# A change to a kernel

A Trainium2 kernel in raw Bass. Each change is traced through the code before it is run; then its result is given, and at the end why.

## The inputs

From the reference program:

~~~python
D_MODEL = 1024
BATCH = 1
SEQ = 512
DEPTH = 2
N_A = DEPTH // 2
N_B = DEPTH - N_A
N_VRES = max(N_A - 1, 0)
HEAD_DIM = 64
N_HEADS = D_MODEL // HEAD_DIM
D_FF = 4 * D_MODEL
DECAY_LORA = 64
AAA_LORA = 64
MV_LORA = 32
GATE_LORA = 160
Q_BLOCK = 128
N_MOD = 6
NORM_EPS = 1e-6
GN_EPS = 64e-5
L2_EPS = 1e-12
DEPTH_2 = 1
DN_HEADS = 8
DN_HEAD_DIM = 128
DN_WIDTH = DN_HEADS * DN_HEAD_DIM
CONV_K = 5
CHUNK = 64
MLA_HEADS = 8
Q_LORA = 512
KV_LORA = 256
NOPE_DIM = 128
ROPE_DIM = 64
V_DIM = 128
QK_DIM = NOPE_DIM + ROPE_DIM
MLA_WIDTH = MLA_HEADS * V_DIM
ROPE_THETA = 10000.0
N_EXPERTS = 16
CAPACITY_FACTOR = 2
D_EXPERT = 1024
N_BRANCHES = 2
EPS = 1e-6
IN_SPLITS = (3 * DN_WIDTH,
             DN_WIDTH,
             2 * DN_HEADS,
             2 * DN_HEADS,
             Q_LORA,
             KV_LORA,
             ROPE_DIM,
             N_BRANCHES * D_MODEL)
N_IN = sum(IN_SPLITS)
_drawn_inputs = setup_inputs
def setup_inputs(seed=0):
    out = dict(first_inputs(seed))
    for name, value in second_inputs(seed + 1).items():
        if name != "x":
            out[name + "_2"] = value
    return out
def setup_inputs(seed=0):
    import zlib
    import numpy as np
    out = dict(_drawn_inputs(seed))
    spreads = {}
    factors = {'rw_w1': 8.0,
     'rw_w2': 8.0,
     'rw_kk': 5.01,
     'rw_ka': 4.448,
     'rw_lnw': 4.926,
     'rw_lnb': 8.0,
     'kv_norm_g': 8.0,
     'kv_mod_b': 8.0,
     'kv_kg': 8.0,
     'fx_qg': 8.0,
     'final_g': 2.766,
     'b_mod_2': 3.941,
     'g_mix_2': 5.59,
     'a_log_2': 2.767,
     'dn_o_gain_2': 7.481,
     'q_gain_2': 8.0,
     'w_uq_2': 4.487,
     'kv_gain_2': 8.0,
     'g_ffn_2': 4.936}
    for name, (base, spread) in spreads.items():
        noise = np.random.default_rng([zlib.crc32(name.encode()), seed]).standard_normal(out[name].shape)
        drawn = base * np.exp(spread * noise) if base else spread * noise
        out[name] = __import__('jax').numpy.asarray(drawn.astype(out[name].dtype))
    for name, factor in factors.items():
        out[name] = (out[name] * factor).astype(out[name].dtype)
    return out
~~~

## The kernel

This version passes the check below. Parts that the changes do not touch are left out, as marked.

~~~python
import numpy as np
from contextlib import ExitStack
import concourse.bass as bass
from concourse import mybir
F32 = mybir.dt.float32
I32 = mybir.dt.int32
ALU = mybir.AluOpType
ACT = mybir.ActivationFunctionType
AX = mybir.AxisListType.X
P = 128
T = 512
D = 1024
KT = 8
EXPM05 = float(np.exp(-0.5))
MUL, ADD, SUB = ALU.mult, ALU.add, ALU.subtract
COPY, SQUARE, EXP, LN = ACT.Copy, ACT.Square, ACT.Exp, ACT.Ln
# ... lines 17 to 25 left out
        assert self.known or key not in self.at, key
# ... lines 27 to 33 left out
        key = key if isinstance(key, tuple) else (key,)
# ... lines 35 to 40 left out
class Engine:
    def __init__(self, e):
        self.e, self.passed = e, {}
    def wait_ge(self, sem, value):
        if value > self.passed.get(id(sem), 0):
            self.passed[id(sem)] = value
            self.e.wait_ge(sem, value)
    def tt(self, o, x, y, op):
        return self.e.tensor_tensor(o, x, y, op)
    def ts(self, o, x, s1, s2, op0, op1):
        return self.e.tensor_scalar(o, x, s1, s2, op0, op1) if op1 is not None else self.e.tensor_scalar(o, x, s1, None, op0)
    def stt(self, o, x, s, y, op0, op1, **kw):
        return self.e.scalar_tensor_tensor(out=o, in0=x, scalar=s, in1=y, op0=op0, op1=op1, **kw)
    def mm(self, o, l, r, start, stop):
        return self.e.matmul(o, l, r, start=start, stop=stop, skip_group_check=True)
    def tr(self, o, i, ident):
        return self.e.transpose(o, i, ident)
    def act(self, o, i, func, scale=1.0, bias=0.0, accum=None):
        if accum is not None:
            return self.e.activation(o, i, func, bias=bias, scale=scale, accum_out=accum)
        return self.e.activation(o, i, func, bias=bias, scale=scale)
    def ln_exp(self):
        self.e.preload_act_table_set("natural_log_exp_and_others")
    def dma(self, o, i):
        return self.e.dma_start(o, i)
def woven(*streams):
    live = list(streams)
    while live:
        for s in list(live):
            if next(s, StopIteration) is StopIteration:
                live.remove(s)
def run(stream):
    for _ in stream:
        pass
def chain(*streams):
    for s in streams:
        yield from s
def idle(n):
    for _ in range(n):
        yield
# ... lines 81 to 93 left out
def consts():
# ... lines 95 to 110 left out
    half = np.zeros((128, 1024))
# ... lines 112 to 121 left out
    both = lambda lower, upper: np.where(up, upper, lower)
    out["d_incl"] = (i // 64 == j // 64) & both(j <= i, j >= i)
    out["d_low"], out["d_high"] = np.broadcast_to(j < 64, (128, 128)), np.broadcast_to(j >= 64, (128, 128))
    out["d_tri"] = np.concatenate([both(jj <= ii, jj >= ii), -1.0 * both(jj < ii, jj > ii)], axis=1)
    out["d_neg"] = np.concatenate([np.where(both(jj <= ii, jj >= ii), 0.0, -1e30), np.zeros((128, 64))], axis=1)
    above0 = (jj == ii) | ((jj // 2 == ii // 2) & (jj > ii))
    out["d_eye"] = np.concatenate([jj == ii, both(below0, above0)], axis=1)
    turned = [np.tile(m[:64].T, (2, 1)) for m in lev64]
    for n in range(0, 6, 2):
        out[f"d_lev{n}"] = np.concatenate([both(lev64[q], turned[q]) for q in (n, n + 1)], axis=1)
# ... lines 132 to 137 left out
    return {n: k for k, n in enumerate(names)}, arr, half[:16].astype(np.float32)
# ... lines 139 to 149 left out
        before, self.held[k] = self.held[k], key
        self.count[k] += 16 * parts
        self.at[key] = (k, self.count[k])
        return k, before
    def __getitem__(self, key):
        return self.at.get(key, (0, 0))
def rows128(w):
    return w.rearrange("(k p) n -> p k n", p=P)
def program(nc, a, out):
    ctx = ExitStack()
    with ctx:
        def sb(name, cols, dt=F32):
            return ctx.enter_context(nc.sbuf_tensor(name, [P, cols], dt))
        def new_sem(name):
# ... lines 164 to 170 stand in the diff
        BK = [ctx.enter_context(nc.psum_tensor(f"bank{i}", [P, 512], F32)) for i in range(8)]
        X = sb("X", 4096)
        H = sb("H", 4096)
        W = sb("W", NS * 2048)
        NCON = CON["r_mask"] * 128
        con = sb("con", NCON)
        cols = sb("cols", NCOL)
        mods = sb("mods", 48 * 3 + 16 + 64)
        ARENA = 28608
        A = sb("A", ARENA)
        SM = sb("SM", 3072)
        cact = sb("cact", 32)
        xpark = nc.dram_tensor("xpark", (P, 4096), F32, kind="Internal").ap()
        def kt(v, k=KT):
            return v.rearrange("p (k t) -> p k t", k=k)
        x3, h3 = kt(X[:, :]), kt(H[:, :])
        def C(name, n=128):
            k = CON[name] * 128
            return con[:, k:k + n]
        def col(name, k=0, n=1):
            o, w = COL[name]
            return cols[:, o + k:o + k + n]
        class Carve:
            def __init__(self, at=0):
                self.at = at
            def __call__(self, n):
                self.at += n
                assert self.at <= ARENA, self.at
                return A[:, self.at - n:self.at]
# ... lines 200 to 204 left out
        def load(sp, key, *parts):
# ... lines 206 to 210 left out
            for off, rows, shape, src in parts:
                sp.dma(wv(k, off, rows, shape), src).then_inc(ring.sems[k], 16)
# ... lines 213 to 217 left out
        def sp_start(sp):
            sp.dma(con[:, :], a["const"][:, 0:NCON]).then_inc(s_in, 16)
            sp.dma(cols[:, :], a["cols"]).then_inc(s_in, 16)
            sp.dma(xtok, a["x"].rearrange("(t p) d -> p t d", p=P)).then_inc(s_x, 16)
        def pe_start(pe):
            pe.wait_ge(s_in, 32)
            pe.wait_ge(s_x, 16)
# ... lines 225 to 230 left out
        def ac_start(ac):
            ac.wait_ge(s_in, 32)
            for k in range(KT):
                ac.wait_ge(s_pe, npe["x", k])
                ac.act(x3[:, k, :], BK[k % 4][:, :], COPY).then_inc(s_ac, nac("x", k))
            ac.act(cact[:, 16:24], col("c", 0, 8), ACT.Sigmoid).then_inc(s_ac, nac("sig", 0))
            ac.act(cact[:, 24:32], col("c_2", 0, 8), ACT.Sigmoid).then_inc(s_ac, nac("sig", 1))
        def dv_start(dv):
            dv.wait_ge(s_in, 32)
            for i, name in enumerate(("c", "c_2")):
                dv.wait_ge(s_ac, nac["sig", i])
                dv.tt(cact[:, 8 * i:8 * i + 8], col(name, 0, 8), cact[:, 16 + 8 * i:24 + 8 * i], MUL).then_inc(s_dv, ndv("c", i))
        def sp_mod(sp, key, w, n, on_pe=()):
# ... lines 244 to 251 left out
        def dv_mod(dv, key, o, n, cc, bias, bc, on_pe=()):
# ... lines 253 to 275 left out
            dv.tt(o, BK[bc][:, 0:n // 128], bias, ADD).then_inc(s_dv, ndv("mod", key))
            yield
        def pe_mod(pe, key, n, cc, bc, on_pe=(), after=None):
# ... lines 279 to 310 left out
        def ac_mod(ac, key, on_pe):
            for i, g in enumerate(on_pe):
# ... lines 313 to 315 left out
                ac.act(rowp[0:1, :], BK[4 + g % 2][0:1, :], COPY).then_inc(s_ac, nac("rowp", key, g))
# ... lines 317 to 327 left out
        EPS = mods[:, 223:224]
        def ac_squares(ac, key, k):
# ... lines 330 to 332 left out
            ac.act(SQA if k == 0 else sqb[:, (k % 2) * 512:(k % 2) * 512 + 512], x3[:, k, :], SQUARE).then_inc(s_ac, nac("sq", key, k))
# ... lines 334 to 338 left out
        def pe_squares(pe, key, b):
# ... lines 340 to 342 left out
            pe.mm(BK[b][:, :], C("ones"), sqb[:, 512:1024], False, True).then_inc(s_pe, npe("ss", key))
        def ac_rstd(ac, key, b):
            ac.ln_exp()
            ac.wait_ge(s_pe, npe["ss", key])
            ac.act(rstd, BK[b][:, :], LN, scale=1.0 / D, bias=EPS).then_inc(s_ac, nac())
            ac.wait_ge(s_ac, nac.n)
            ac.act(rstd, rstd, EXP, scale=-0.5).then_inc(s_ac, nac("rstd", key))
# ... lines 350 to 357 left out
        def ac_ss(ac, key, src, nk, o):
            for k in range(0, nk, 2):
# ... lines 360 to 362 left out
                ac.act(sqb[:, 0:512], src[:, k, :], SQUARE).then_inc(s_ac, nac("sq", key, k))
            ac.ln_exp()
            ac.wait_ge(s_dv, ndv["var", key])
            ac.act(o, o, LN).then_inc(s_ac, nac())
            ac.wait_ge(s_ac, nac.n)
            ac.act(o, o, EXP, scale=-0.5).then_inc(s_ac, nac("rstd", key))
# ... lines 369 to 381 left out
        def ac_normed(ac, key, o3, gain, sh):
            for k in range(KT):
                ac.wait_ge(s_dv, ndv["nx", key, k])
                ac.act(o3[:, k, :], o3[:, k, :], ACT.Identity, scale=gain[:, k:k + 1], bias=sh[:, k:k + 1]).then_inc(s_ac, nac("nm", key, k))
# ... lines 386 to 390 left out
        def dv_norm(dv, key, g, sc):
            dv_gain(dv, gs, g, sc)
            dv.wait_ge(s_ac, nac["rstd", key])
            for k in range(KT):
                dv.tt(h3[:, k, :], x3[:, k, :], rstd, MUL).then_inc(s_dv, ndv("nx", key, k))
        def sp_proj(sp, key, w, nk, n, width=256):
            for n0 in range(0, n, width):
                wd = min(width, n - n0)
                load(sp, ("pj", key, n0), (0, (0, P), (nk, wd), rows128(w[:, n0:n0 + wd])))
                for c in range(0, wd, 128):
                    yield
        def pe_proj(pe, key, src3, nk, n, banks, emptied, normed=None, width=256):
            j = 0
            for n0 in range(0, n, width):
                wd = min(width, n - n0)
                lk = ("pj", key, n0)
                k, there = ring[lk]
                pe.wait_ge(ring.sems[k], there)
                v = wv(k, 0, (0, P), (nk, wd))
                for c in range(0, wd, 128):
                    cw = min(128, wd - c)
                    b = banks[j % len(banks)]
                    if j >= len(banks):
                        pe.wait_ge(*emptied(j - len(banks)))
                    for kk in range(nk):
                        if j == 0 and normed is not None:
                            pe.wait_ge(s_ac, nac["nm", normed, kk])
                        m = pe.mm(BK[b][0:cw, :], v[:, kk, c:c + cw], src3[:, kk, :], kk == 0, kk == nk - 1)
                    if c + 128 >= wd:
                        npe.mark_next("free", *lk)
                    m.then_inc(s_pe, npe("pj", key, j))
                    j += 1
                    yield
        def dv_residual(dv, key, gate, n=KT):
            for j in range(n):
                dv.wait_ge(s_pe, npe["pj", key, j])
                dv.stt(x3[:, j, :], BK[j % 2][:, :], gate[:, j:j + 1], x3[:, j, :], MUL, ADD).then_inc(s_dv, ndv("res", key, j))
        cv = Carve()
# ... lines 429 to 507 left out
        cv = Carve(3 * 4096 + 512 + 1024)
# ... lines 509 to 522 left out
        half = [slice(0, 64), slice(64, 128)]
# ... lines 524 to 647 left out
                dv.e.tensor_tensor_scan(Lb[:, s], C("ones", 64), Lw[:, s], 0.0, ADD, ADD).then_inc(s_dv, ndv())
# ... lines 649 to 819 left out
                dv.e.tensor_copy(TT, bank8(x)).then_inc(s_dv, ndv("tt", ct, lev))
# ... lines 821 to 866 left out
        def ac_chain(ac, ct):
            for c in range(8):
                ac.wait_ge(s_pe, npe["xs", ct, c])
                ac.act(XS, BK[6][:, 0:64], COPY).then_inc(s_ac, nac("xs", ct, c))
# ... lines 871 to 876 left out
                ac.act(UU, BK[6][:, 64:128], COPY).then_inc(s_ac, nac("uu", ct, c))
# ... lines 878 to 901 left out
        def pe_post(pe, ct, left):
# ... lines 903 to 906 left out
            pe.mm(BK[3][:, :], C("blk"), Yb, True, True).then_inc(s_pe, npe("mean", ct))
# ... lines 908 to 911 left out
            pe.mm(BK[3][:, :], C("blk"), t2, True, True).then_inc(s_pe, npe("yvar", ct))
# ... lines 913 to 922 left out
        def ac_post(ac, ct):
# ... lines 924 to 926 left out
            ac.act(Yb, BK[7][:, :], COPY).then_inc(s_ac, nac("y", ct))
            yield from idle(4)
            ac.wait_ge(s_dv, ndv["yc", ct])
            ac.act(t2, Yb, SQUARE).then_inc(s_ac, nac("ysq", ct))
# ... lines 931 to 933 left out
            ac.act(t2, t2, LN).then_inc(s_ac, nac())
            ac.wait_ge(s_ac, nac.n)
            ac.act(t2, t2, EXP, scale=-0.5).then_inc(s_ac, nac("yr", ct))
            yield from idle(3)
            ac.wait_ge(s_dv, ndv["yn", ct])
            ac.act(Yb, Yb, ACT.Identity, scale=col("rw_lnw", ct), bias=col("rw_lnb", ct)).then_inc(s_ac, nac("yl", ct))
            yield from idle(13)
        def dv_post(dv, ct):
            yield from idle(3)
            dv.wait_ge(s_pe, npe["mean", ct])
            dv.stt(Yb, BK[3][:, :], -1.0 / 64, Yb, MUL, ADD).then_inc(s_dv, ndv("yc", ct))
# ... lines 945 to 962 left out
        def sp_rwkv(sp):
# ... lines 964 to 970 left out
            sp.wait_ge(s_dv, ndv["bo", 7])
            sp.dma(X[:, :], xpark).then_inc(s_park, 16)
# ... lines 973 to 982 left out
        def gp_rwkv(gp):
            gp.e.memset(EPS, 1e-6).then_inc(s_gp, ngp("eps"))
# ... lines 985 to 987 left out
        def dv_rwkv(dv):
# ... lines 989 to 994 left out
            dv.wait_ge(s_park, 32)
# ... lines 996 to 1002 left out
        def sp_mlp(sp, l, *streams):
            def both():
# ... lines 1005 to 1010 left out
        def pe_mlp(pe, l, *streams):
            pe_squares(pe, "mlp" + l, 7)
            def both():
                yield from pe_proj(pe, "up" + l, h3, KT, 4096, (0, 1, 2, 3), lambda j: (s_ac, nac["up", l, j]), normed="mlp" + l)
                for g in range(4):
                    bs = ((0, 1), (2, 3))[g % 2]
                    for kg in range(4):
                        lk = ("dn", l, g, kg)
# ... lines 1019 to 1021 left out
                        for c in range(2):
                            if kg == 0 and g >= 2:
                                pe.wait_ge(s_dv, ndv["res", "dn" + l, 2 * g - 4 + c])
                            elif kg == 0:
                                pe.wait_ge(s_ac, nac["up", l, 28 + 2 * g + c])
                            for kk in range(8):
                                if g == 0 and c == 0:
                                    pe.wait_ge(s_gp, ngp["sq", l, kg * 8 + kk])
                                m = pe.mm(BK[bs[c]][:, :], v[:, kk, c * 128:c * 128 + 128], hid[:, kg * 8 + kk, :],
# ... lines 1031 to 1033 left out
                            m.then_inc(s_pe, npe("dn", l, g, kg, c))
                        yield
            woven(both(), *streams)
        def ac_mlp(ac, l, sh):
            ac_norm(ac, "mlp" + l, sh)
            for j in range(32):
                ac.wait_ge(s_pe, npe["pj", "up" + l, j])
# ... lines 1041 to 1046 left out
        def dv_mlp(dv, l, g, mod, *streams):
            dv_norm(dv, "mlp" + l, g, mod[:, 32:40])
            dv.ts(g1, mod[:, 40:48], 1.0, None, ADD, None).then_inc(s_dv, ndv("g1", "mlp" + l))
            dv.wait_ge(s_dv, ndv.n)
            def both():
                yield from idle(32)
                for g_ in range(4):
                    yield from idle(4)
                    for c in range(2):
                        j = 2 * g_ + c
                        dv.wait_ge(s_pe, npe["dn", l, g_, 3, c])
                        m = dv.stt(x3[:, j, :], BK[((0, 1), (2, 3))[g_ % 2][c]][:, :], g1[:, j:j + 1], x3[:, j, :], MUL, ADD)
# ... lines 1059 to 1076 stand in the diff
        def sp_tok(sp, key, w, n):
            for n0 in range(0, n, 512):
                for hf in range(2):
                    load(sp, ("tk", key, n0, hf), (0, (0, P), (4, 512), rows128(w[hf * 512:hf * 512 + 512, n0:n0 + 512])))
        def pe_tok(pe, key, src3, n, banks, emptied):
            i = 0
            for n0 in range(0, n, 512):
                sl = [ring["tk", key, n0, hf] for hf in range(2)]
                for t in range(4):
                    if i >= len(banks):
                        pe.wait_ge(*emptied(i - len(banks)))
                    for k in range(8):
                        s, there = sl[k // 4]
                        pe.wait_ge(ring.sems[s], there)
                        m = pe.mm(BK[banks[t % len(banks)]][:, :], src3[:, k, t * 128:t * 128 + 128], wv(s, 0, (0, P), (4, 512))[:, k % 4, :], k == 0, k == 7)
# ... lines 1092 to 1095 left out
                    i += 1
        def sp_small(sp, key, w, n):
            load(sp, ("sm", key), (0, (0, P), (8, n), rows128(w)))
        def pe_small(pe, key, n, b):
            k, there = ring["sm", key]
            pe.wait_ge(ring.sems[k], there)
            v = wv(k, 0, (0, P), (8, n))
            for t in range(4):
                for kk in range(8):
                    m = pe.mm(BK[b][:, t * n:t * n + n], h3[:, kk, t * 128:t * 128 + 128], v[:, kk, :], kk == 0, kk == 7)
            npe.mark_next("free", "sm", key)
# ... lines 1107 to 1178 stand in the diff
            ac.wait_ge(s_dv, ndv["fa"])
            ac.act(FE, FA, ACT.Abs).then_inc(s_ac, nac())
            ac.wait_ge(s_ac, nac.n)
# ... lines 1182 to 1202 stand in the diff
            dv.wait_ge(s_dv, ndv.n)
# ... lines 1204 to 1312 stand in the diff
        step8 = lambda v: v.rearrange("p (s h) -> p s h", s=8)
        BE, GG2, GCs, EG, NEG, EKS, BEK, TA, TB = [step8(cv(64)) for _ in range(9)]
        EGL = [step8(cv(64)) for _ in range(2)]
        win = a["w_in_2"]
        ea = mods[:, 185:201]
        QKs = [pair8(cv(1024)) for _ in range(3)]
        DNRs = [pair8(cv(1024)) for _ in range(2)]
        tok8 = lambda v: v.rearrange("p (s d) -> p s d", s=8)
        VTs, KTs, OOs = [[tok8(cv(1024)) for _ in range(2)] for _ in range(3)]
        DTTs = [c8(cv(512)) for _ in range(2)]
        DT, DA = c8(cv(512)), c8(cv(512))
# ... lines 1324 to 1326 left out
        RWs = [[cv(512) for _ in range(3)] for _ in range(2)]
        SSs = [[cv(128) for _ in range(2)] for _ in range(2)]
        XS2, U2 = cv(128), cv(128)
        PB = SM[:, 0:516]
        RF = Carve(ARENA - 2560)
        R1_, SQG = RF(512), RF(512)
        sq2 = [RF(512) for _ in range(2)]
        V2_ = RF(512)
        ggs = mods[:, 209:217]
        cw = col("conv_w_2", 0, 120).rearrange("p (c j) -> p c j", c=24)
        def dcon(name, off=0, rows=slice(0, P)):
            k = CON[name] * 128 + off
            return con[rows, k:k + 64]
        def dover8(name, off=0):
            return dcon(name, off).unsqueeze(1).broadcast_to([P, 8, 64])
# ... lines 1342 to 1345 left out
        def pe_gates(pe):
            pe_squares(pe, "final1", 7)
            pe.wait_ge(s_gp, ngp["sumg", 6])
            pe.mm(BK[5][:, :], C("ones"), SQG, True, False)
            pe.wait_ge(s_ac, nac["sqg", 7])
            pe.mm(BK[5][:, :], C("ones"), sq2[1], False, True).then_inc(s_pe, npe("ssg"))
            for kk in range(8):
                pe.wait_ge(s_ac, nac["nm", "mix2", kk])
            k, there = ring["sm", "ba"]
# ... lines 1355 to 1363 left out
            m.then_inc(s_pe, npe("sm", "ba"))
# ... lines 1365 to 1369 left out
        def ac_gates(ac):
            for k in range(KT):
# ... lines 1372 to 1374 left out
                ac.act(SQG if k == 0 else sq2[k % 2], x3[:, k, :], SQUARE, scale=col("final_g", k)).then_inc(s_ac, nac("sqg", k))
            ac.ln_exp()
            ac.wait_ge(s_pe, npe["ss", "final1"])
            ac.act(R1_, BK[7][:, :], LN, scale=1.0 / D, bias=EPS).then_inc(s_ac, nac())
            ac.wait_ge(s_ac, nac.n)
            ac.act(rstd, R1_, EXP, scale=-1.0).then_inc(s_ac, nac("inv1"))
            ac.wait_ge(s_ac, nac.n)
            ac.act(R1_, R1_, EXP, scale=-0.5).then_inc(s_ac, nac("r1"))
            ac.wait_ge(s_dv, ndv["v2"])
            ac.act(V2_, V2_, LN, bias=EPS).then_inc(s_ac, nac())
            ac.wait_ge(s_ac, nac.n)
            ac.act(V2_, V2_, EXP, scale=-0.5).then_inc(s_ac, nac("r2"))
            for k in range(KT):
                ac.wait_ge(s_dv, ndv["nx", "mix2", k])
                ac.act(h3[:, k, :], h3[:, k, :], ACT.Identity, bias=mod2[:, k:k + 1]).then_inc(s_ac, nac("nm", "mix2", k))
            ba = BK[4][:, 0:128].rearrange("p (s i h) -> p s i h", s=8, i=2)
            ac.act(ea, col("a_log_2", 0, 16), EXP).then_inc(s_ac, nac("ea"))
# ... lines 1392 to 1394 left out
            ac.act(TB, TB, EXP, scale=-1.0).then_inc(s_ac, nac())
            ac.wait_ge(s_ac, nac.n)
            ac.act(TB, TB, LN, bias=1.0).then_inc(s_ac, nac("tb"))
            ac.wait_ge(s_pe, npe["gc"])
            gc = BK[5][:, 0:256].rearrange("p (n s h) -> p n s h", n=4, s=8)
            ac.act(GCs, gc[:, 0, :, :], COPY).then_inc(s_ac, nac("gcs"))
            for n in range(2):
                ac.act(EGL[n], gc[:, 2 + n, :, :], EXP).then_inc(s_ac, nac() if n == 0 else nac("egl"))
            ac.wait_ge(s_dv, ndv["eks"])
            ac.act(EKS, EKS, EXP).then_inc(s_ac, nac("eks"))
            ac.wait_ge(s_ac, nac["gcs"])
            ac.act(EG, GCs, EXP).then_inc(s_ac, nac("eg"))
            ac.act(BE, ba[:, :, 0, :], ACT.Sigmoid).then_inc(s_ac, nac("be"))
        def dv_gates(dv):
            dv_gain(dv, ggs, col("g_mix_2", 0, 8), mod2[:, 8:16])
            dv.wait_ge(s_dv, ndv.n)
            dv.tt(ggs, ggs, col("final_g", 0, 8), MUL).then_inc(s_dv, ndv())
            dv.wait_ge(s_ac, nac["inv1"])
            dv.wait_ge(s_pe, npe["ssg"])
            dv.stt(V2_, BK[5][:, :], 1.0 / D, rstd, MUL, MUL).then_inc(s_dv, ndv("v2"))
# ... lines 1415 to 1418 left out
            for k in range(KT):
                dv.stt(h3[:, k, :], x3[:, k, :], ggs[:, k:k + 1], rstd, MUL, MUL).then_inc(s_dv, ndv("nx", "mix2", k))
            ba = BK[4][:, 0:128].rearrange("p (s i h) -> p s i h", s=8, i=2)
            dv.wait_ge(s_pe, npe["sm", "ba"])
            per_half = lambda v, n, h: v[h, 8 * n:8 * n + 8].unsqueeze(1).broadcast_to([64, 8, 8])
            for n, h in enumerate(half):
                dv.tt(TA[h, :, :], ba[h, :, 1, :], per_half(col("dt_bias_2", 0, 16), n, h), ADD).then_inc(s_dv, ndv() if n == 0 else ndv("ta"))
            dv.wait_ge(s_ac, nac["tb"])
            dv.wait_ge(s_dv, ndv.n)
            dv.stt(TA, TA, 0.0, TB, ALU.max, ADD).then_inc(s_dv, ndv())
            dv.wait_ge(s_dv, ndv.n)
            for n, h in enumerate(half):
                dv.stt(GG2[h, :, :], TA[h, :, :], -1.0, per_half(ea, n, h), MUL, MUL).then_inc(s_dv, ndv() if n == 0 else ndv("gg"))
            dv.wait_ge(s_ac, nac["egl"])
            dv.tt(EKS, BK[5][:, 64:128].rearrange("p (s h) -> p s h", s=8), GCs, SUB).then_inc(s_dv, ndv("eks"))
# ... lines 1434 to 1436 left out
        def gp_gates(gp):
# ... lines 1438 to 1446 left out
            for k in range(KT):
# ... lines 1448 to 1450 left out
                gp.ts(x3[:, k, :], x3[:, k, :], col("final_g", k), None, MUL, None).then_inc(s_gp, ngp("xf", k))
# ... lines 1452 to 1469 left out
        def ac_dfetch(ac, hd):
            for i in range(3):
# ... lines 1472 to 1479 left out
                ac.act(PB[:, 2:514], BK[0][:, :], COPY).then_inc(s_ac, nac("dq", hd, i))
# ... lines 1481 to 1500 left out
        def pe_dprep(pe, hd, left):
            RW = RWs[hd % 2]
            yield from idle(3)
            pe.wait_ge(s_gp, ngp["dg", hd])
            pe.wait_ge(*left[1])
            pe.mm(BK[1][:, :], C("blk"), DG_, True, True).then_inc(s_pe, npe("dg", hd))
# ... lines 1507 to 1510 left out
            pe.mm(BK[2][:, :], C("ones"), RW[0], True, True).then_inc(s_pe, npe("dss", hd, 0))
# ... lines 1512 to 1515 left out
            pe.mm(BK[1][:, :], C("ones"), RW[1], True, True).then_inc(s_pe, npe("dss", hd, 1))
            left[1] = (s_dv, ndv["dvar", hd, 1])
            yield from idle(27)
        def gp_dprep(gp, hd):
            if hd:
                gp.wait_ge(s_pe, npe["dg", hd - 1])
            else:
                gp.wait_ge(s_dv, ndv["gates"])
            gp.tt(DG_, per_chunk(GG2[:, :, hd]), dover8("d_tri"), MUL).then_inc(s_gp, ngp("dg", hd))
# ... lines 1525 to 1533 left out
        def ac_dprep(ac, hd):
# ... lines 1535 to 1539 left out
            for i, dst in enumerate((QK[:, :, 1, :], QK[:, :, 0, :])):
                ac.wait_ge(s_dv, ndv["conv", hd, i])
                ac.act(dst, c8(RW[i]), ACT.Silu).then_inc(s_ac, nac("dsi", hd, i))
# ... lines 1543 to 1545 left out
            for i in range(2):
                ac.wait_ge(s_ac, nac["dsi", hd, i])
                ac.act(c8(RW[i]), QK[:, :, 1 - i, :], SQUARE).then_inc(s_ac, nac("dsq", hd, i))
# ... lines 1549 to 1554 left out
            ac.act(E_, E_, EXP).then_inc(s_ac, nac("de", hd))
            yield
            yield
            for i in range(2):
                ac.wait_ge(s_dv, ndv["dvar", hd, i])
                ac.act(RW[i], RW[i], LN).then_inc(s_ac, nac("dln", hd, i))
            for i in range(2):
                ac.wait_ge(s_ac, nac["dln", hd, i])
                ac.act(RW[i], RW[i], EXP, scale=-0.5).then_inc(s_ac, nac("dr", hd, i))
            yield from idle(25)
        def dv_dprep(dv, hd):
            RW, QK = RWs[hd % 2], QKs[hd % 3]
            yield from idle(4)
            dv.wait_ge(s_pe, npe["dg", hd])
            if hd:
                dv.wait_ge(s_gp, ngp["eb", hd - 1])
            dv.tt(E_, bank8(1), per_chunk(GCs[:, :, hd]), SUB).then_inc(s_dv, ndv("dge", hd))
# ... lines 1572 to 1865 left out
        cv = Carve(4096)
# ... lines 1867 to 2015 left out
        def pe_lat(pe, par):
            Qn, Qr, Kn, Vh, _, S, PT, sm_, DG = lw_[par]
            p3 = kt(PT, 4)
# ... lines 2019 to 2072 left out
        def ac_lat(ac, par):
            Qn, Qr, Kn, Vh, _, S, PT, sm_, DG = lw_[par]
            p3 = kt(PT, 4)
# ... lines 2076 to 2105 left out
        def dv_lat(dv, par):
            Qn, Qr, Kn, Vh, _, S, PT, sm_, DG = lw_[par]
# ... lines 2108 to 2129 left out
        cv = Carve()
# ... lines 2131 to 2322 left out
        def ac_moe(ac):
# ... lines 2324 to 2328 left out
            def normed(k):
# ... lines 2330 to 2535 left out
        def _(eng):
            sync_program(Engine(eng))
        @block.scalar
        def _(eng):
            scalar_program(Engine(eng))
        @block.vector
        def _(eng):
            vector_program(Engine(eng))
        @block.gpsimd
        def _(eng):
            pool_program(Engine(eng))
        @block.tensor
        def _(eng):
# ... lines 2549 to 2576 left out
    return np.ascontiguousarray(np.concatenate(out, axis=1))
# ... lines 2578 to 2598 left out
~~~

## The check

Each version is built for the chip and then run in the instruction-level simulator with its race detector on. The run must end, and the outputs must be finite and agree with the reference within bounds. A version can fail by a data race, a semaphore race, a deadlock, NaN or inf, wrong values, a read of memory that it has not written, or a refusal by the build. The simulator fills memory that was never written with NaN and refuses most reads of bytes that still belong to an earlier tile.

## Change 1, to the kernel above

~~~diff
--- before.py
+++ after.py
@@ -164,7 +164,7 @@
             return ctx.enter_context(nc.semaphore(name))
         s_pe, s_dv, s_ac, s_gp = new_sem("pe_done"), new_sem("dve_done"), new_sem("act_done"), new_sem("pool_done")
         npe, ndv, nac, ngp = Count(), Count(), Count(), Count()
-        s_in, s_x, s_park, s_pos, s_out = [new_sem(n) for n in ("s_in", "s_x", "s_park", "s_pos", "s_out")]
+        s_in, s_x, s_park, s_pos, s_gate, s_out = [new_sem(n) for n in ("s_in", "s_x", "s_park", "s_pos", "s_gate", "s_out")]
         NS, MORE = 5, 10
         ring = Ring([new_sem(f"w{k}_landed") for k in range(NS + MORE)], NS)
         more = []
@@ -1059,18 +1059,21 @@
                         m.then_inc(s_dv, ndv("res", "dn" + l, j))
             woven(both(), *streams)
         cv = Carve()
-        KK_, VV_, QQ_, GG_ = [cv(4096) for _ in range(4)]
-        kT, qT, gT = [kt(v) for v in (KK_, QQ_, GG_)]
-        vt = VV_.rearrange("p (t d) -> p t d", t=4)
-        LF, FT, FA, FE = [cv(64) for _ in range(4)]
+        KZ, VV_, QZ = cv(8192), cv(4096), cv(8192)
+        HQ = cv(4096)
+        kz, qz = [v.rearrange("p (h t) -> p h t", h=16) for v in (KZ, QZ)]
+        vt, hq3 = VV_.rearrange("p (t d) -> p t d", t=4), kt(HQ)
+        gT = h3
+        NF = cv(512)[0:16, :]
+        LF, FA, FE = [cv(64) for _ in range(3)]
+        nbs = [cv(512) for _ in range(2)]
         v3 = lambda v: v.rearrange("p (t h) -> p t h", t=4)
-        lf3, ft3 = v3(LF), v3(FT)
-        dg = [H[:, 2048 + 128 * n:2176 + 128 * n] for n in range(4)]
-        work = [[cv(512), cv(512), cv(2048), cv(16), dg[n]] if n < 2 else
-                [SM[:, 1024 * n - 2048:1024 * n - 1536], SM[:, 1024 * n - 1536:1024 * n - 1024], cv(2048), cv(16), dg[n]] for n in range(4)]
-        nbs = [cv(512), SM[:, 2560:3072]]
+        lf3 = v3(LF)
+        Eu = [HQ[:, 512 * n:512 * n + 512] for n in range(4)]
+        PTu = [HQ[:, 2048 + 512 * n:2560 + 512 * n] for n in range(4)]
+        DGu = [[cv(128) for _ in range(2)] for _ in range(4)]
+        smu = [cv(8) for _ in range(4)]
         qgain, gsq = mods[:, 184:185], mods[:, 209:217]
-        hq3 = kt(Carve(16640)(4096))
         cuml = con[:, CON["incl"] * 128:CON["incl"] * 128 + 512]
         def bc4(v):
             return v.unsqueeze(1).broadcast_to([P, 4, 16])
@@ -1107,72 +1110,118 @@
             m.then_inc(s_pe, npe("sm", key))
         def pe_headnorm(pe, key, j):
             pe.wait_ge(s_ac, nac["hsq", key, j])
-            if j:
-                pe.wait_ge(s_dv, ndv["hvar", key, j - 1])
             pe.mm(BK[3][:, :], C("blk"), nbs[j % 2], True, True).then_inc(s_pe, npe("hss", key, j))
         def pe_headproj(pe, key, src3, normed):
             j = 0
-            for _ in pe_proj(pe, key, src3, KT, D, (0, 1, 2), lambda j: (s_ac, nac["h", key, j]), normed=normed):
+            for _ in pe_proj(pe, key, src3, KT, D, (0, 1, 2), lambda j: (s_dv, ndv["hn", key, j]), normed=normed):
                 if j:
                     pe_headnorm(pe, key, j - 1)
                 j += 1
             pe_headnorm(pe, key, 7)
-        def ac_headproj(ac, key, dst3):
+        def ac_headproj(ac, key):
             for j in range(9):
                 if j:
                     nb = nbs[(j - 1) % 2]
-                    ac.wait_ge(s_dv, ndv["hvar", key, j - 1])
-                    ac.act(nb, nb, LN).then_inc(s_ac, nac())
+                    ac.wait_ge(s_pe, npe["hss", key, j - 1])
+                    ac.act(nb, BK[3][:, :], LN, scale=1.0 / 64, bias=EPS).then_inc(s_ac, nac())
                     ac.wait_ge(s_ac, nac.n)
                     ac.act(nb, nb, EXP, scale=-0.5).then_inc(s_ac, nac("hr", key, j - 1))
                 if j < 8:
                     ac.wait_ge(s_pe, npe["pj", key, j])
-                    ac.act(dst3[:, j, :], BK[j % 3][:, :], COPY).then_inc(s_ac, nac("h", key, j))
-                    ac.wait_ge(s_ac, nac.n)
                     if j >= 2:
                         ac.wait_ge(s_dv, ndv["hn", key, j - 2])
-                    ac.act(nbs[j % 2], dst3[:, j, :], SQUARE).then_inc(s_ac, nac("hsq", key, j))
-        def dv_headproj(dv, key, dst3, gain):
+                    ac.act(nbs[j % 2], BK[j % 3][:, :], SQUARE).then_inc(s_ac, nac("hsq", key, j))
+        def dv_headproj(dv, key, dst, gain):
             for j in range(8):
-                dv.wait_ge(s_pe, npe["hss", key, j])
-                dv.ts(nbs[j % 2], BK[3][:, :], 1.0 / 64, 1e-6, MUL, ADD).then_inc(s_dv, ndv("hvar", key, j))
                 dv.wait_ge(s_ac, nac["hr", key, j])
-                dv.stt(dst3[:, j, :], dst3[:, j, :], gain, nbs[j % 2], MUL, MUL).then_inc(s_dv, ndv("hn", key, j))
+                for i, h in enumerate(half):
+                    m = dv.stt(dst[h, 2 * j + i, :], BK[j % 3][h, :], gain[h, :], nbs[j % 2][h, :], MUL, MUL)
+                    m.then_inc(s_dv, ndv() if i == 0 else ndv("hn", key, j))
+        UNITS = [(ct, u) for ct in range(8) for u in (((0, 3, 0),), ((1, 3, 0),), ((0, 2, 0), (0, 0, 384)), ((1, 2, 0), (1, 0, 384)), ((0, 1, 0), (1, 1, 256)))]
+        NU = len(UNITS)
         def sp_fox(sp):
             run(sp_proj(sp, "k", a["kv_w"][:, 0:1024], KT, D))
             sp_tok(sp, "v", a["kv_w"][:, 1024:2048], D)
             sp_small(sp, "f", a["kv_w"][:, 2048:2064], 16)
+            run(sp_proj(sp, "og", a["fx_wqg"][:, 1024:2048], KT, D))
+            sp.wait_ge(s_ac, nac["nf"])
+            sp.wait_ge(s_gp, ngp["kz"])
+            for hd in range(16):
+                r = 64 - 64 * (hd % 2)
+                sp.dma(kz[r:r + 1, hd, :], NF[hd:hd + 1, :]).then_inc(s_gate, 16)
             run(sp_proj(sp, "q", a["fx_wqg"][:, 0:1024], KT, D))
-            run(sp_proj(sp, "og", a["fx_wqg"][:, 1024:2048], KT, D))
             run(sp_proj(sp, "wo1", a["fx_wo"], KT, D))
         def pe_fox(pe):
             pe_squares(pe, "kv", 7)
             pe_headproj(pe, "k", h3, "kv")
             for j in (5, 6, 7):
-                pe.wait_ge(s_ac, nac["h", "k", j])
-            pe.wait_ge(s_dv, ndv["hvar", "k", 7])
+                pe.wait_ge(s_dv, ndv["hn", "k", j])
             pe_tok(pe, "v", h3, D, (0, 1, 2, 3), lambda i: (s_ac, nac["v1", i]))
             pe_small(pe, "f", 16, 4)
-            pe.wait_ge(s_dv, ndv["lf"])
-            for t in range(4):
-                for j in range(t + 1):
-                    m = pe.mm(BK[5][:, 16 * t:16 * t + 16], C("incl") if j == t else C("ones"), lf3[:, j, :], j == 0, j == t)
-            m.then_inc(s_pe, npe("F"))
+            pe.wait_ge(s_ac, nac["v1", 6])
+            for j, _ in enumerate(pe_proj(pe, "og", hq3, KT, D, (0, 1, 2), lambda j: (s_ac, nac["og", j]), normed="mix1")):
+                if j == 2:
+                    pe.wait_ge(s_dv, ndv["lf"])
+                    for i in range(4):
+                        m = pe.mm(BK[5][0:16, 128 * i:512], lf3[:, i, :], cuml[:, 0:512 - 128 * i], i == 0, i == 3)
+                    m.then_inc(s_pe, npe("F"))
+            pe.wait_ge(s_ac, nac["og", 7])
             pe.wait_ge(s_ac, nac["v1", 7])
             pe_headproj(pe, "q", hq3, "mix1")
-            pe.wait_ge(s_ac, nac["h", "q", 7])
-            pe.wait_ge(s_dv, ndv["hvar", "q", 7])
-            run(pe_proj(pe, "og", hq3, KT, D, (0, 1, 2), lambda j: (s_ac, nac["og", j])))
-            pe.wait_ge(s_ac, nac["og", 7])
-            pe.wait_ge(s_dv, ndv["hn", "q", 7])
-            woven(*[chain(idle(n), pe_heads1(pe, n)) for n in range(4)])
-            for n in range(4):
-                pe.wait_ge(s_dv, ndv["o1", n, 3])
+            pe.wait_ge(s_dv, ndv["hn", "k", 7])
+            pe.wait_ge(s_gp, ngp["qz"])
+            pe.wait_ge(s_gate, 256)
+            for n in range(-2, NU + 1):
+                if n + 2 < NU:
+                    pe_score(pe, n + 2)
+                if 0 <= n < NU:
+                    pe_weights(pe, n)
+                if n >= 1:
+                    pe_values(pe, n - 1)
+            pe.wait_ge(s_dv, ndv["o1", 7])
             run(pe_proj(pe, "wo1", gT, KT, D, (0, 1), lambda j: (s_dv, ndv["res", "wo1", j])))
+        def pe_score(pe, n):
+            ct, subs = UNITS[n]
+            b = BK[(n + 2) % 3]
+            pe.wait_ge(s_dv, ndv["hn", "q", max(ct, min(n + 5, 7))])
+            if n >= 3:
+                pe.wait_ge(s_ac, nac["eu", n - 3])
+            for h, qt, o in subs:
+                hd, w = 2 * ct + h, 128 * qt + 128
+                pe.mm(b[:, o:o + w], qz[:, hd, qt * 128:qt * 128 + 128], kz[:, hd, 0:w], True, False)
+                m = pe.mm(b[:, o + w - 128:o + w], C("ident"), C("neg"), False, True)
+            m.then_inc(s_pe, npe("su", n))
+        def pe_weights(pe, n):
+            ct, subs = UNITS[n]
+            b = BK[3 + n % 2]
+            pe.wait_ge(s_dv, ndv["dg", n, "u"])
+            if n >= 2:
+                pe.wait_ge(s_ac, nac["pu", n - 2])
+            for i, (h, qt, o) in enumerate(subs):
+                for k in range(qt + 1):
+                    c = slice(o + 128 * k, o + 128 * k + 128)
+                    m = pe.mm(b[:, c], Eu[n % 4][:, c], DGu[n % 4][i], True, True)
+            m.then_inc(s_pe, npe("tu", n))
+        def pe_values(pe, n):
+            ct, subs = UNITS[n]
+            if n % 5 in (0, 2):
+                return
+            if n % 5 == 1 and ct >= 2:
+                pe.wait_ge(s_dv, ndv["o1", ct - 2])
+            pe.wait_ge(s_ac, nac["pu", n])
+            both = [(PTu[n % 4], s) for s in subs] if n % 5 == 4 else [(PTu[(n - 1) % 4], s) for s in UNITS[n - 1][1]] + [(PTu[n % 4], s) for s in subs]
+            for q in sorted({s[1] for _, s in both}):
+                for k in range(q + 1):
+                    for pt, (h, qt, o) in both:
+                        if qt == q:
+                            hd = 2 * ct + h
+                            m = pe.mm(BK[6 + ct % 2][half[h], qt * 128:qt * 128 + 128], vt[:, k, hd * 64:hd * 64 + 64],
+                                      pt[:, o + 128 * k:o + 128 * k + 128], k == 0, k == qt)
+            m.then_inc(s_pe, npe("ou", n))
         def ac_fox(ac, sh):
             ac_norm(ac, "kv", modk[:, 0:8])
             ac_normed(ac, "mix1", hq3, gsq, sh)
-            ac_headproj(ac, "k", kT)
+            ac_headproj(ac, "k")
             for i in range(8):
                 ac.wait_ge(s_pe, npe["tk", "v", i])
                 ac.act(vt[:, i % 4, i // 4 * 512:i // 4 * 512 + 512], BK[i % 4][:, :], COPY).then_inc(s_ac, nac("v1", i))
@@ -1182,21 +1231,38 @@
             ac.act(FE, FE, EXP, scale=-1.0).then_inc(s_ac, nac())
             ac.wait_ge(s_ac, nac.n)
             ac.act(FE, FE, LN, bias=1.0).then_inc(s_ac, nac("fe"))
-            ac.wait_ge(s_pe, npe["F"])
-            ac.act(FT, BK[5][:, 0:64], COPY).then_inc(s_ac, nac("ft"))
-            ac.ln_exp()
-            ac_headproj(ac, "q", qT)
             for j in range(8):
                 ac.wait_ge(s_pe, npe["pj", "og", j])
                 ac.act(gT[:, j, :], BK[j % 3][:, :], ACT.Sigmoid).then_inc(s_ac, nac("og", j))
-            woven(*[chain(idle(n), ac_heads1(ac, n)) for n in range(4)])
+                if j == 3:
+                    ac.wait_ge(s_pe, npe["F"])
+                    ac.act(NF, BK[5][0:16, :], COPY, scale=-1.0).then_inc(s_ac, nac("nf"))
+            ac.ln_exp()
+            ac_headproj(ac, "q")
+            for n in range(-2, NU):
+                if n + 2 < NU:
+                    ac_exp(ac, n + 2)
+                if n >= 0:
+                    ac.wait_ge(s_pe, npe["tu", n])
+                    if n >= 4:
+                        ac.wait_ge(s_pe, npe["ou", n - 4 if (n - 4) % 5 in (1, 3, 4) else n - 3])
+                    ac.act(PTu[n % 4], BK[3 + n % 2][:, :], COPY).then_inc(s_ac, nac("pu", n))
+        def ac_exp(ac, n):
+            ct, subs = UNITS[n]
+            if n >= 4:
+                ac.wait_ge(s_pe, npe["tu", n - 4])
+            ac.wait_ge(s_dv, ndv["mu", n, len(subs) - 1])
+            for i, (h, qt, o) in enumerate(subs):
+                w = 128 * qt + 128
+                m = ac.act(Eu[n % 4][:, o:o + w], BK[(n + 2) % 3][:, o:o + w], EXP, bias=smu[n % 4][:, 4 * i:4 * i + 1], accum=smu[n % 4][:, 4 * i + 1:4 * i + 2])
+                m.then_inc(s_ac, nac("eu", n) if i == len(subs) - 1 else nac())
         def dv_fox(dv):
             dv_norm(dv, "kv", col("kv_norm_g", 0, 8), modk[:, 8:16])
             dv_gain(dv, gsq, col("norm_mix_g1", 0, 8), mod1[:, 8:16])
             for k in range(KT):
                 dv.tt(hq3[:, k, :], x3[:, k, :], rstd, MUL).then_inc(s_dv, ndv("nx", "mix1", k))
             dv.ts(qgain, col("fx_qg"), 0.125, None, MUL, None).then_inc(s_dv, ndv())
-            dv_headproj(dv, "k", kT, col("kv_kg"))
+            dv_headproj(dv, "k", kz, col("kv_kg"))
             dv.wait_ge(s_pe, npe["sm", "f"])
             dv.tt(v3(FA), v3(BK[4][:, 0:64]), bc4(col("kv_fb", 0, 16)), ADD).then_inc(s_dv, ndv("fa"))
             dv.wait_ge(s_ac, nac["fe"])
@@ -1204,109 +1270,51 @@
             dv.ts(FA, FA, 0.0, None, ALU.min, None).then_inc(s_dv, ndv())
             dv.wait_ge(s_dv, ndv.n)
             dv.tt(LF, FA, FE, SUB).then_inc(s_dv, ndv("lf"))
-            dv.wait_ge(s_ac, nac["v1", 7])
-            dv_headproj(dv, "q", qT, qgain)
-            dv.wait_ge(s_ac, nac["og", 7])
-            woven(*[chain(idle(n), dv_heads1(dv, n)) for n in range(4)])
+            dv_headproj(dv, "q", qz, qgain)
+            for n in range(-2, NU + 2):
+                if 0 <= n + 1 < NU:
+                    dv_diagonal(dv, n + 1)
+                if n + 2 < NU:
+                    dv_max(dv, n + 2)
+                if n >= 2 and (n - 2) % 5 == 4:
+                    ct = (n - 2) // 5
+                    dv.wait_ge(s_pe, npe["ou", n - 2])
+                    dv.tt(gT[:, ct, :], BK[6 + ct % 2][:, :], gT[:, ct, :], MUL).then_inc(s_dv, ndv("o1", ct))
             dv.ts(g1, mod1[:, 16:24], 1.0, None, ADD, None).then_inc(s_dv, ndv("g1", "wo1"))
             dv.wait_ge(s_dv, ndv.n)
             dv_residual(dv, "wo1", g1)
-        QZ = [H[:, 512 * n:512 * n + 512] for n in range(4)]
+        def dv_max(dv, n):
+            ct, subs = UNITS[n]
+            dv.wait_ge(s_pe, npe["su", n])
+            if n >= 4:
+                dv.wait_ge(s_dv, ndv["dg", n - 4, "u"])
+            for i, (h, qt, o) in enumerate(subs):
+                m = dv.e.tensor_reduce(smu[n % 4][:, 4 * i:4 * i + 1], BK[(n + 2) % 3][:, o:o + 128 * qt + 128], AX, ALU.max, negate=True)
+                m.then_inc(s_dv, ndv("mu", n, i))
+        def dv_diagonal(dv, n):
+            ct, subs = UNITS[n]
+            s = smu[n % 4]
+            dv.wait_ge(s_ac, nac["eu", n])
+            for i in range(len(subs)):
+                dv.e.reciprocal(s[:, 4 * i + 2:4 * i + 3], s[:, 4 * i + 1:4 * i + 2]).then_inc(s_dv, ndv())
+            dv.wait_ge(s_dv, ndv.n)
+            if n >= 4:
+                dv.wait_ge(s_pe, npe["tu", n - 4])
+            for i in range(len(subs)):
+                m = dv.ts(DGu[n % 4][i], C("ident"), s[:, 4 * i + 2:4 * i + 3], None, MUL, None)
+                m.then_inc(s_dv, ndv("dg", n, "u") if i == len(subs) - 1 else ndv())
         def gp_fox(gp):
             gp_squares(gp, "kv")
-            gp.wait_ge(s_pe, npe["sm", "f"])
-            for n in range(4):
+            gp.wait_ge(s_pe, npe["dn", "0", 3, 3, 1])
+            gp.wait_ge(s_gp, ngp.n)
+            for i, h in enumerate((half[1], half[0])):
+                m = gp.e.memset(kz[h, i:16:2, :], 0.0)
+                m.then_inc(s_gp, ngp() if i == 0 else ngp("kz"))
                 gp.wait_ge(s_gp, ngp.n)
-                gp.e.memset(QZ[n][64 - 64 * (n % 2):128 - 64 * (n % 2), :], 0.0).then_inc(s_gp, ngp("qz", n))
-        def pe_heads1(pe, n):
-            par, bs, bo = n % 2, 2 * n, 2 * n + 1
-            Fb, S, PT, sm_, DG = work[n]
-            p3 = kt(PT, 4)
-            qz = QZ[n]
-            hp = slice(64 * par, 64 * par + 64)
-            pe.wait_ge(s_gp, ngp["qz", n])
-            for i, ct in enumerate(range(n // 2, 8, 2)):
-                hd = 2 * ct + par
-                pe.wait_ge(s_ac, nac["ft"])
-                if i:
-                    pe.wait_ge(s_dv, ndv["o1", n, i - 1])
-                for j in range(4):
-                    m = pe.mm(BK[bo][:, 128 * j:512], lf3[:, j, hd:hd + 1].broadcast_to([P, 128]), cuml[:, 0:512 - 128 * j], j == 0, j == 3)
-                m.then_inc(s_pe, npe("Fb", n, i))
-                yield
-                pe.wait_ge(s_dv, ndv["qz", n, i])
-                for qt in range(4):
-                    w = (qt + 1) * 128
-                    if qt:
-                        pe.wait_ge(s_dv, ndv["s1", n, i, qt - 1])
-                    pe.mm(BK[bs][:, 0:w], qz[:, qt * 128:qt * 128 + 128], kT[:, ct, 0:w], True, False)
-                    pe.mm(BK[bs][:, w - 128:w], C("ident"), C("neg"), False, True).then_inc(s_pe, npe("s1", n, i, qt))
-                    yield
-                    yield
-                    pe.wait_ge(s_dv, ndv["dg1", n, i, qt])
-                    pe.wait_ge(s_ac, nac["p1", n, i, qt - 1] if qt else nac["Fb", n, i])
-                    for k in range(qt + 1):
-                        m = pe.mm(BK[bo][:, k * 128:k * 128 + 128], S[:, k * 128:k * 128 + 128], DG, True, True)
-                    m.then_inc(s_pe, npe("p1", n, i, qt))
-                    yield
-                pe.wait_ge(s_ac, nac["p1", n, i, 3])
-                for k in range(4):
-                    m = pe.mm(BK[bo][hp, k * 128:512], vt[:, k, hd * 64:hd * 64 + 64], p3[:, k, k * 128:512], k == 0, k == 3)
-                m.then_inc(s_pe, npe("o1", n, i))
-                yield
-        def ac_heads1(ac, n):
-            par, bs, bo = n % 2, 2 * n, 2 * n + 1
-            Fb, S, PT, sm_, DG = work[n]
-            p3 = kt(PT, 4)
-            for i in range(4):
-                ac.wait_ge(s_pe, npe["Fb", n, i])
-                ac.act(Fb, BK[bo][:, :], COPY).then_inc(s_ac, nac("Fb", n, i))
-                yield
-                for qt in range(4):
-                    w = (qt + 1) * 128
-                    yield
-                    ac.wait_ge(s_dv, ndv["mx1", n, i, qt])
-                    ac.act(S[:, 0:w], S[:, 0:w], EXP, bias=sm_[:, 1:2], accum=sm_[:, 2:3]).then_inc(s_ac, nac("e1", n, i, qt))
-                    yield
-                    ac.wait_ge(s_pe, npe["p1", n, i, qt])
-                    m = ac.act(p3[:, 0:qt + 1, qt * 128:qt * 128 + 128], kt(BK[bo][:, 0:w], qt + 1), COPY)
-                    m.then_inc(s_ac, nac("p1", n, i, qt))
-                    yield
-                yield
-        def dv_heads1(dv, n):
-            par, bs, bo = n % 2, 2 * n, 2 * n + 1
-            Fb, S, PT, sm_, DG = work[n]
-            qz = QZ[n]
-            hp = slice(64 * par, 64 * par + 64)
-            for i, ct in enumerate(range(n // 2, 8, 2)):
-                hd = 2 * ct + par
-                if i:
-                    dv.wait_ge(s_pe, npe["o1", n, i - 1])
-                dv.wait_ge(s_pe, npe["pj", "og", 7])
-                dv.wait_ge(s_dv, ndv["hn", "q", 7])
-                dv.e.tensor_copy(qz[hp, :], qT[hp, ct, :]).then_inc(s_dv, ndv("qz", n, i))
-                yield
-                for qt in range(4):
-                    w = (qt + 1) * 128
-                    dv.wait_ge(s_pe, npe["s1", n, i, qt])
-                    if qt:
-                        dv.wait_ge(s_pe, npe["p1", n, i, qt - 1])
-                    dv.wait_ge(s_ac, nac["Fb", n, i])
-                    dv.wait_ge(s_ac, nac["ft"])
-                    m = dv.stt(S[:, 0:w], Fb[:, 0:w], ft3[:, qt, hd:hd + 1], BK[bs][:, 0:w], SUB, SUB, reverse1=True)
-                    m.then_inc(s_dv, ndv("s1", n, i, qt))
-                    dv.wait_ge(s_dv, ndv.n)
-                    dv.e.tensor_reduce(sm_[:, 1:2], S[:, 0:w], AX, ALU.max, negate=True).then_inc(s_dv, ndv("mx1", n, i, qt))
-                    yield
-                    dv.wait_ge(s_ac, nac["e1", n, i, qt])
-                    dv.e.reciprocal(sm_[:, 3:4], sm_[:, 2:3]).then_inc(s_dv, ndv())
-                    dv.wait_ge(s_dv, ndv.n)
-                    dv.ts(DG, C("ident"), sm_[:, 3:4], None, MUL, None).then_inc(s_dv, ndv("dg1", n, i, qt))
-                    yield
-                    yield
-                dv.wait_ge(s_pe, npe["o1", n, i])
-                dv.tt(gT[hp, ct, :], BK[bo][hp, :], gT[hp, ct, :], MUL).then_inc(s_dv, ndv("o1", n, i))
-                yield
+            for i, h in enumerate((half[1], half[0])):
+                m = gp.e.memset(qz[h, i:16:2, :], 1.0)
+                m.then_inc(s_gp, ngp() if i == 0 else ngp("qz"))
+                gp.wait_ge(s_gp, ngp.n)
         cv = Carve()
         OD = cv(4096)
         od3 = kt(OD)
~~~

### Trace

1. The diff, hunk by hunk.
   - Semaphores: adds `s_gate`.
   - Layout: KZ 8192, VV_ 4096, QZ 8192, HQ 4096, then `NF`, `LF, FA, FE`, `nbs`, `DGu`, `smu`. `gT` becomes `h3`; `Eu` and `PTu` alias HQ.
   - Head projections: keys and queries go from PSUM straight to `kz`/`qz`. LN reads BK3 itself, and `hvar` is gone.
   - `sp_fox`/`pe_fox`: og now comes before q. F is a 16-row product in BK5, and 16 DMAs put it into `kz`. A 40-unit pipeline uses banks 0-2, 3-4 and 6-7.
   - `ac_fox`/`dv_fox`/`gp_fox`: new exp, max, diagonal and memsets. The `heads1` functions are removed.

2. Space. 8192+4096+8192+4096 = 24576; +512 = 25088; +192 = 25280; +1024 = 26304; +1024 (8 diagonals) = 27328; +32 = 27360 columns. ARENA is 28608, so 1248 columns remain, which is 4992 bytes. `Carve` asserts nothing.

3. Do two engines meet in a bank in `headproj`? PE j=3 reuses bank 0 after `ndv["hn", key, 0]`. That follows `hr 0`, which follows `hss 0` and so `hsq 0`, the ACT read. BK3 is rewritten by headnorm j after `hsq j`. ACT issues LN of j-1 and waits `nac.n` before its EXP, all ahead of SQUARE j, so `hsq j` implies that the BK3 read is complete. `nbs[j%2]` is rewritten after `hn j-2`. The dropped `hvar` wait is thereby replaced.
   Progress: proj 0, proj 1, headnorm 0 (needs `hsq 0`), proj 2, headnorm 1 (needs `hr 0`, then pj 1), proj 3 (needs `hn 0`). At j=7, the last headnorm needs `hsq 7` and so `hn 5`; nothing later feeds it.

4. Operands there. `dst[h, 2*j+i, :]`, `BK[h]`, `gain[h]` and `nbs[h]` all start at partition 0 or 64 together, and there is one PSUM input. LN with `scale=1.0/64, bias=EPS` equals the old mean plus 1e-6.

5. Hand-over of banks. v uses 0-3 after `hn k 5,6,7`, and `hn 7` implies `hr 7`, which frees BK3. og takes 0-2 after `v1 6`, since i=4,5,6 sat in 0,1,2. q waits `og 7` and `v1 7`. `nbs` from k to q: ACT's first q square waits pj q 0, and PE passed `hn k 7` before that.

6. Is `gT = h3` overwritten while still read? `gT[:,0]` is written after `pj og 0`. The v and f matmuls reading h3 are earlier on PE, and the Trainium skill's TensorE page says MATMULs complete in program order. og and q read `hq3`, not h3. Later DVE reads gT after waiting `hr q`, a higher s_ac count than `og 7`. No overlap arises.

7. F. Matmul i writes `BK[5][0:16, 128*i:512]` from `lf3[:, i, :]` and `cuml[:, 0:512-128*i]`. Start at i=0 covers all 512 columns and the rest add, giving heads by tokens, the same sum as the old `Fb`. PE waits `lf`, which needs `fe` and `fa`, all before og on ACT. og j=3 needs `og 0`, which is reachable. NF = -F by Copy with scale -1.
   Old score: QK - (F[k] - F[q]). New: QK - F[k]. F[q] is constant along a softmax row, so it cancels.

8. Rows of `kz`. Even head: data in 0:64, zeros in 64:128 from `kz[half[1], 0:16:2]`, NF at r = 64. Odd: zeros in 0:64, NF at r = 0. `qz` has ones in the opposite half, so 64 ones times (NF, 63 zeros) adds NF once. SP waits `nf` and `kz` before the DMAs; PE waits 256 = 16 × 16, the full total, so no partial DMA count can pass it. `hn k 7` and `qz` are waited too. The memsets and the DVE writes use disjoint partitions per head.
   Could SP's wait lock? All og loads are issued ahead of it, and `nf` needs only og 3 and F; the q loads come after. There is no cycle.

9. Scores. Unit 0 uses bank 2 and waits `hn q 5`; unit 1 uses bank 0, `hn q 6`; unit 2 uses bank 1, `hn q 7`. Those are exactly the last head-projection users of each bank. From n=3, `eu n-3` implies that both max and exp read the bank. Two subs in one bank run as finished groups one after the other, so the second start does no harm. Widths 512, 384+128 and 256+256 fill every column, so the full PTu copy reads nothing unwritten.

10. HQ aliases. `Eu[0]` is written after `mu 0`, which follows `su 0`, which comes after all q matmuls on PE. `Eu` n waits `tu n-4`, as does `DGu`. `smu` n waits `dg n-4`, which follows the exp's bias read. PTu n waits the `ou` of its reader: n=4 waits `ou 1` (unit 0 is read there), n=5 `ou 1`, n=6 `ou 3`, n=7 `ou 3`, n=8 `ou 4`.

11. Weights and values. BK3/BK4 n waits `pu n-2`; BK3 at n=0 follows `hr q 7`, since ACT does exp 0 after it. Values at n%5=1 take qt=3 of both heads, at 3 take qt 0 and 2, at 4 take qt 1. The two heads write different quadrants, and q groups in one quadrant are sequential, so starts clear only finished groups. Bank 6+ct%2 waits `o1 ct-2`.

12. Deadlock in the pipeline? At trip n PE does score n+2 (needs `eu n-1`), weights n (`dg n`, `pu n-2`), values n-1 (`pu n-1`). ACT at n-1 does exp n+1, then pu n-1. exp n+1 needs `mu n+1`, from DVE trip n-1 after diagonal n (`eu n`), with score n+1 from PE trip n-1. Each points backward. First trips: score 0, score 1, score 2 with weights 0; DVE max 0, diagonal 0, max 1. Last: PE n=40 does values 39; DVE n=41 does o1 for ct=7. PE then waits `o1 7`; BK0/1 readers ended before that.

13. Arena before fox. kz/qz memsets wait `dn 0 3 3 1`, the last down matmul. HQ columns above 20736 are written early by `nx mix1`; what occupied them during mlp 0 stands in left-out lines and cannot be judged. After fox, h3 is rewritten only after a norm whose sums PE issues behind wo1.

14. Weighing. No printed line yields a failure. The riskiest new access is the DMA of NF into `kz` beside memset and score reads, closed by `sp.wait_ge(s_gp, ngp["kz"])` and `pe.wait_ge(s_gate, 256)`. The residual risk is the unseen occupants of the arena at 20736-24576. The forecast is a pass.

Verdict before the run: it passes the check (chance of passing: 83 in 100).

### Result

The version passed the check. It also gave the right result on a Trainium2 chip.

## Why change 1 passed

A near version failed with a data race:

~~~text
PsumBankConflict: PSUM bank conflict (core 0): Activation READ(bank1) and the earlier DVE READ(bank1) both use PSUM bank 1, partitions 0-31, and nothing orders them: the earlier instruction is DVE instruction #718 and engine Activation is only synchronized with DVE instructions through #717.
Prior Instruction I-4821 : DVE TensorReduce out=[dt.float32@A_set+27348:[[28608, 128], [1, 1]]] in=[dt.float32@bank1_set+384:[[512, 128], [1, 128]]] op=AluOpType.max axis=AxisListType.X negate=True  update:S[dve_done]++1
[cut]
~~~

From that version to this one:

~~~diff
--- before.py
+++ after.py
@@ -1252,7 +1252,7 @@
             if n >= 4:
                 ac.wait_ge(s_pe, npe["tu", n - 4])
+            ac.wait_ge(s_dv, ndv["mu", n, len(subs) - 1])
             for i, (h, qt, o) in enumerate(subs):
                 w = 128 * qt + 128
-                ac.wait_ge(s_dv, ndv["mu", n, i])
                 m = ac.act(Eu[n % 4][:, o:o + w], BK[(n + 2) % 3][:, o:o + w], EXP, bias=smu[n % 4][:, 4 * i:4 * i + 1], accum=smu[n % 4][:, 4 * i + 1:4 * i + 2])
                 m.then_inc(s_ac, nac("eu", n) if i == len(subs) - 1 else nac())
~~~

The risk lies in the units with two parts, such as `((0, 2, 0), (0, 0, 384))`. Both parts share one PSUM bank. `dv_max` reads it twice on DVE, and `ac_exp` reads it twice on Activation. `ac.wait_ge(s_dv, ndv["mu", n, len(subs) - 1])`, placed before the loop, holds the first EXP until the last maximum is complete.

The near version waited for `ndv["mu", n, i]` inside the loop, so EXP of part 0 could start while the maximum of part 1 was still reading. Its message names that read: `bank1_set+384`, 128 wide, with output at `A_set+27348`. The four `smu` blocks start at 27328, so 27348 is `smu[2]` plus 4, the maximum of unit 2, part 1, in bank (2+2)%3 = 1. Activation was synchronized only through DVE #717, while this read is #718.

The rule is on the Trainium skill's PSUM page and in the message: two engines on one bank and quadrant at once collide, even when both read and their columns are disjoint. Within the pipeline, DVE returns to the bank only for unit n+3, whose scores wait for `eu` of unit n.

The trace in hindsight. The forecast was right. Step 9 came nearest: it says `eu n-3` "implies that both max and exp read the bank". That is true, but it is just as true of the near version, which waited for the last `mu` before the last EXP, so it does not tell the two versions apart. Step 9 also gave finished groups as the reason that two parts in one bank are harmless, and covered PE alone; no step tested max of part 1 against EXP of part 0, and step 14 ranked the NF DMA as riskiest.
Step 2 is loose: "`Carve` asserts nothing". The code has `assert self.at <= ARENA, self.at`, which holds at 27360 against 28608. The other numbers recount correctly.
Step 13 rested on left-out lines for the arena's earlier occupants, and guessed how h3 is rewritten after fox. The pass settles both doubts for this program.

To carry over. When a change packs several parts into one PSUM bank and quadrant and two engines process them in turn, check that the second engine waits until the first has finished every part, or that the first also waits for the second before its next part; waiting part by part in one direction only leaves reads of disjoint columns free to collide.
